# A change to a kernel

A Trainium2 kernel in raw Bass. Each change is traced through the code before it is run; then its result is given, and at the end why.

## The inputs

From the reference program:

~~~python
D_MODEL = 1024
BATCH = 1
SEQ = 128
DEPTH = 2
DEC_BATCH = 1
DEC_SEQ = 256
PAST_LEN = 128
GRID_W = 64
N_HEADS = 4
DK = D_MODEL // 8
DV = D_MODEL // 4
DK_TOT = N_HEADS * DK
DV_TOT = N_HEADS * DV
GATE_RANK = 16
GATE_TAU = 16.0
CHUNK = 64
N_GLA = (DEPTH + 1) // 2
N_MLSTM = DEPTH // 2
GLA_IN = 2 * DK_TOT + 2 * DV_TOT + 2 * GATE_RANK
MLSTM_IN = 2 * DK_TOT + 2 * DV_TOT + 4 * N_HEADS
N_GROUPS = 4
EXPERTS_PER_GROUP = 8
N_EXPERTS = N_GROUPS * EXPERTS_PER_GROUP
D_EXPERT = D_MODEL // 4
TOP_K_IN_GROUP = 2
DN_ALPHA = (2.0 * DEPTH) ** 0.25
DN_BETA = (8.0 * DEPTH) ** -0.25
LN_EPS = 1e-5
kernel_name = "hybrid_gla_mlstm_hmoe_diffusion_step"
F32 = jnp.float32
~~~

The reference program's inputs, by name, type and shape:

~~~text
x_prompt: float32 [1, 128, 1024]
x_sample: float32 [1, 256, 1024]
state_gla_S: float32 [1, 1, 2, 4, 128, 256]
state_mlstm_C: float32 [1, 1, 2, 4, 128, 256]
state_mlstm_n: float32 [1, 1, 2, 4, 128]
state_mlstm_m: float32 [1, 1, 2, 4]
c: float32 [1, 1024]
c_ctx: float32 [1024]
gla_w_in: float32 [1, 1024, 3104]
gla_w_gate: float32 [1, 2, 16, 512]
gla_b_gate: float32 [1, 2, 512]
gla_norm_g: float32 [1, 1024]
gla_w_out: float32 [1, 1024, 1024]
mlstm_w_in: float32 [1, 1024, 3088]
mlstm_b_gates: float32 [1, 4, 4]
mlstm_norm_g: float32 [1, 1024]
mlstm_w_out: float32 [1, 1024, 1024]
adaln_w: float32 [2, 1024, 6144]
adaln_b: float32 [2, 6144]
ln_g: float32 [2, 2, 1024]
ln_b: float32 [2, 2, 1024]
moe_w_group: float32 [2, 1024, 4]
moe_b_group: float32 [2, 4]
moe_w_expert: float32 [2, 1024, 32]
moe_b_expert: float32 [2, 32]
moe_w_gate: float32 [2, 32, 1024, 256]
moe_w_up: float32 [2, 32, 1024, 256]
moe_w_down: float32 [2, 32, 256, 1024]
~~~

## The kernel

This version passes the check below. Parts that the changes do not touch are left out, as marked.

~~~python
from contextlib import ExitStack
import numpy as np
import concourse.bass as bass
from concourse import mybir
F32 = mybir.dt.float32
BF16 = mybir.dt.bfloat16
I32 = mybir.dt.int32
ALU = mybir.AluOpType
ACT = mybir.ActivationFunctionType
AX = mybir.AxisListType.X
P = 128
D = 1024
KD = D // P
DEPTH = 2
N_CTX, N_LAT = 128, 256
N = N_CTX + N_LAT
NT = N // P
# ... lines 18 to 26 left out
NE = NGRP * EPG
# ... lines 28 to 31 left out
CAP = 64
NS = 2 * N
NSP = NS + CAP
MAXJ = N // CAP - 1
MAXL = (NS - 1) // CAP
SC = NS // P
G = 2
PIECE = 2048
NPAIR = NE // G
FAR = NE * CAP
BLOCKS = N // CAP
# ... lines 43 to 66 left out
AT = {what: divmod(n, 3) for n, what in enumerate(PIECES)}
EXP_AT = [AT["exp", l, 0, 0][0] for l in range(DEPTH)]
assert all(AT["exp", l, 0, 0][1] == 0 and EXP_AT[l] % G == 0 for l in range(DEPTH))
MOD_BANK = {(0, 0): 2, (0, 1): 3, (0, 2): 4, (1, 0): 4, (1, 1): 4, (1, 2): 4}
AFTER = ((0, 3), (1, 0), (1, 3))
OUT_K = (4, 2, 2)
PIECE_OF = (0, 0, 0, 0, 1, 1, 2, 2)
OUT_BANK = (0, 1, 6, 7, 2, 3)
# ... lines 75 to 80 stand in the diff
X_SLOT = (2, 1, 0)
SC_FIRST = -(-(N + CAP) // P)
EARLY_SUMS, HIDDEN_SUMS, VALUE_SUMS = ((1, 0), (1, 1), (2, 1)), ((2, 0),), ((0, 0), (0, 1))
N_STATES = (10, 4)
FILL = (((), (3,), (5,), (6, 7)), (2, 4))
CHAIN = {(1, 0): (2, 3, 4, 5), (1, 1): (5, 4, 3, 2), (0, 0): (0, 1), (0, 1): (1, 0)}
# ... lines 87 to 92 stand in the diff
        for lat, d in chain:
            if s < len(chain[lat, d]):
                out.append((lat, d, s, chain[lat, d][s], (not lat) or s < len(chain[lat, d]) - 1))
# ... lines 96 to 106 left out
def backbone_step(nc, A, O):
    ctx = ExitStack()
    with ctx:
# ... lines 110 to 113 left out
        bank = [ctx.enter_context(nc.psum_tensor(f"bank{i}", [P, 512], F32)) for i in range(8)]
# ... lines 115 to 152 left out
        cb = sb("cb", [P, KD, 2])
# ... lines 154 to 172 left out
        ROWS = 2 * 2 * D
        REGION = 19372 + D + ROWS
        region = sb("region", [P, REGION])
        gate_row = region[:, REGION - ROWS:REGION - 2 * D].rearrange("p (a b) -> p a b", a=2)
        ln_row = region[:, REGION - 2 * D:REGION].rearrange("p (a b) -> p a b", a=2)
        taken = {"mix": 0, "moe": 0}
        def part(stage, *dims):
            size = int(np.prod(dims))
            a = taken[stage]
            taken[stage] += size
            assert taken[stage] <= REGION, (stage, taken)
            v = region[:, a:a + size]
            if len(dims) == 2:
                v = v.rearrange("p (a b) -> p a b", a=dims[0])
            if len(dims) == 3:
                v = v.rearrange("p (a b c) -> p a b c", a=dims[0], b=dims[1])
            if len(dims) == 4:
                v = v.rearrange("p (a b c d) -> p a b c d", a=dims[0], b=dims[1], c=dims[2])
            return v
        oT = part("mix", KD, N)
        early = oT.rearrange("p a b -> p (a b)")
        slot_i = early[:, 0:NS].bitcast(I32)
        post = early[:, 2 * NS:2 * NS + 3 * HALF].rearrange("p (a b) -> p a b", a=3)
# ... lines 196 to 235 left out
        mst = sb("mst", [H, 2, 2, 5])
        decr = sb("decr", [H, 2, NT])
        cols = sb("cols", [P, 18, H])
# ... lines 239 to 245 stand in the diff
        htok = part("moe", NT, D)
        ysb = part("moe", 2, D)
        cwp = part("moe", N)
        ctmp = part("moe", N)
        sg = part("moe", DE)
        hid = part("moe", DE)
        hidT = part("moe", FE, G * CAP)
        xs = part("moe", KD, G * CAP)
# ... lines 254 to 262 left out
        e4 = part("moe", NT, NGRP, EPG)
        es = part("moe", NT, EPG)
        esc = part("moe", NT, EPG)
        eoh = part("moe", 2, NT, EPG)
        o12 = part("moe", 2, NT, NE)
        prod = part("moe", 2, NT, NE)
        early_i = early[:, NS:NS + NPAIR + NE].bitcast(I32)
# ... lines 270 to 273 left out
        slt = part("moe", NT, NE)
        assert taken["moe"] <= REGION - ROWS, taken
# ... lines 276 to 279 left out
        xrows = [htok[:, t, :] for t in range(NT)] + [ysb[:, s, :] for s in range(2)] + [xlast]
# ... lines 281 to 283 left out
        hi, mid, lo = bf(htok[:, 0, 0:HALF]), bf(htok[:, 0, HALF:D]), bf(htok[:, 1, 0:HALF])
        onehot = bf(htok[:, 1, HALF:HALF + N_LAT // 2])
        cwc = htok[:, 1, HALF + P:HALF + 2 * P]
        wlat = htok[:, 1, HALF + 2 * P:HALF + 2 * P + 1]
# ... lines 288 to 296 left out
        S = {n: sem(n) for n in (
            "small_in", "c_in", "state_in", "consts", "sc_zero", "silu_c", "mod_sb", "mod_cols", "mod_ready", "h_a", "h_d", "gate_ps", "gate_ev", "glr_in",
            "bias_in", "gate_st", "tokens_in", "rows_in", "z_acc", "ln_var", "ln_std", "ln_coef", "hat_a", "hat_d", "turn_a", "turn_d",
            "ht_a", "ht_d", "x_new", "y_a", "y_d",
# ... lines 301 to 305 left out
            "cw_ready", "cw_step", "comb_done", "acc_done", "xs_ready", "gu_ready", "sg_ready", "hid_ready", "ht_ready", "ht_sb", "ya_ready", "yb_ready", "ya_sb", "yb_sb", "y_cut", "y_rest",
# ... lines 307 to 315 left out
        X = [{n: sem(f"x{n}{l}") for n in ("l0", "l1", "l2", "xs", "u0", "gu", "sg", "hid", "ht", "hts", "yb", "yas", "ybs", "cw", "cb")} for l in range(DEPTH)]
# ... lines 317 to 334 left out
        def _(sp):
# ... lines 336 to 341 left out
            for what in PIECES:
# ... lines 343 to 367 left out
                p0 = l * NE // G
# ... lines 369 to 371 left out
                def up_weights(i):
# ... lines 373 to 377 left out
                    else:
                        sp.wait_ge(S["gu_ready"], i + p0)
                    for u in range(G):
                        bring(i, u, 1)
                def down_weights(i):
                    if not (isinstance(i, int) and i == 0):
                        sp.wait_ge(S["yb_ready"], i + p0)
# ... lines 385 to 404 left out
                sp.wait_ge(S["gu_ready"], 1 + p0)
# ... lines 406 to 409 left out
                sp.wait_ge(S["gu_ready"], 2 + p0)
# ... lines 411 to 420 left out
                n_ext = sp.value_load(xlisti[0:1, 2 * MAXL:2 * MAXL + 1], min_val=0, max_val=MAXL)
                with sp.If(n_ext > 0):
                    with sp.Fori(0, n_ext) as i:
                        e = sp.value_load(xlisti[0:1, bass.ds(i, 1)], min_val=0, max_val=NE - 1)
                        for j, freed in enumerate(("u0", "gu", "yb")):
                            sp.wait_ge(X[l][freed], i + 1)
                            sp.dma_start(ring[:, 0, X_SLOT[j], :],
# ... lines 428 to 437 stand in the diff
        def _(pool):
            steps = [0]
            def own(ins):
# ... lines 441 to 445 left out
            def store_gate(l, y):
                n = l * MROUNDS + 1 + y
                pool.wait_ge(S["mod_sb"], n + 1)
                for i in range(2):
                    c = 2 * y + i
                    pool.dma_start(gate_store[2 * l + y, :, i * HALF:(i + 1) * HALF], modrow[c * P // CT:c * P // CT + 2, :])\
                        .then_inc(S["gate_st"], 16)
            def bring_rows(x):
                pool.wait_ge(S["gate_st"], 32 * (x + 1))
                pool.dma_start(gate_row[:, :, :], gate_store[x:x + 1].broadcast_to([P, 2, D])).then_inc(S["rows_in"], 16)
# ... lines 456 to 464 stand in the diff
            def gather_rows(l):
                pool.wait_ge(S["h_out"], 16 * NT * (l + 1))
                for n, group in enumerate(ROW_GROUPS):
# ... lines 468 to 503 left out
            own(pool.iota(slot_i[:, :], pattern=[[1, NS]], base=0, channel_multiplier=0))
# ... lines 505 to 508 left out
            for j in range(MAXJ):
                ins = pool.memset(jcap[:, j, :], float(CAP * (j + 1)))
# ... lines 511 to 514 left out
            col_i, e_i = early_i[:, 0:NPAIR], early_i[:, NPAIR:NPAIR + NE]
            own(pool.iota(col_i, pattern=[[G * CAP, NPAIR]], base=0, channel_multiplier=1))
            own(pool.tensor_copy(colq[:, :], col_i))
            own(pool.tensor_copy(colw[0:CAP, :], colq[0:CAP, 0:1]))
            own(pool.tensor_scalar(colw[CAP:P, :], colq[CAP:P, 0:1], float(-CAP), None, ALU.add))
# ... lines 520 to 523 left out
            own(pool.iota(e_i, pattern=[[CAP, NE]], base=0, channel_multiplier=0))
# ... lines 525 to 534 left out
            for l in range(DEPTH):
# ... lines 536 to 553 left out
                if l == 0:
# ... lines 555 to 567 left out
                    pool.wait_ge(S["acc_done"], 1)
# ... lines 569 to 580 left out
        def _(pe):
# ... lines 582 to 711 left out
            def attend_mlstm(h):
# ... lines 713 to 758 left out
                def inter(s):
                    for d in range(2):
# ... lines 761 to 765 left out
                        if t < NT - 1:
                            den(d, slice(0, P), t, left, src)
                        ins = main(d, slice(0, P), t, left, src, False)
# ... lines 769 to 776 left out
            def chain(h, inter, fill):
# ... lines 778 to 782 left out
                for s in range(4):
# ... lines 784 to 787 left out
                    for lat in (1, 0):
# ... lines 789 to 803 left out
                        for i, (d, n) in enumerate(make):
# ... lines 805 to 807 left out
                        for d, n in make:
                            (bk, col), _ = places[n_ds[0] - base]
                            q = slice((n % 2) * CH, (n % 2 + 1) * CH)
# ... lines 811 to 814 left out
            def out_products(l, t, y, ks):
                b = bank[OUT_BANK[2 * t + y]]
                for k in ks:
# ... lines 818 to 820 left out
                    ins = mm(b[:, :], oT[:, k, t * P:(t + 1) * P], w[:, at * HALF:(at + 1) * HALF], k == 0, k == KD - 1)
# ... lines 822 to 824 left out
                    if t == NT - 1:
                        if k in (3, 5, 7):
                            read_pieces.append(j) if k == KD - 1 else ins.then_inc(used[j], 1)
# ... lines 828 to 834 stand in the diff
            def logits(l, t):
                w = NGRP + NE
                c = slice(t * w, (t + 1) * w)
# ... lines 838 to 892 left out
            def gather(l):
                add_input(l, EARLY_SUMS)
                for n, group in enumerate(ROW_GROUPS):
# ... lines 896 to 898 left out
                    for b in group:
                        for t in range(NT):
                            ins = mm(bank[6][:, b:b + 1], sel[:, t, b * P:(b + 1) * P], tokid[:, t:t + 1], t == 0, t == NT - 1)
# ... lines 902 to 924 left out
            def up_half(j, sig=None, places=None):
                if places is None:
                    places = [ring[:, u, j, :] for u in range(G)]
                for k in range(j * KD // 2, (j + 1) * KD // 2):
                    for u in range(G):
                        at = (k - j * KD // 2) * 2 * DE
                        ins = pe.matmul(bank[6][u * CAP:(u + 1) * CAP, :], xs[:, k, u * CAP:(u + 1) * CAP],
                                        places[u][:, at:at + 2 * DE], start=k == 0, stop=k == KD - 1, skip_group_check=True)
                        if sig is not None and k == (j + 1) * KD // 2 - 1:
                            ins.then_inc(sig, 1)
                return ins
            def turn_hidden(sig):
                for f in range(FE):
                    ins = pe.transpose(bank[7][:, f * P:(f + 1) * P], hid[:, f * P:(f + 1) * P], ident[:, :])
                ins.then_inc(sig, 1)
            def down(y, sig, slot=2, turned=hidT):
                for f in range(FE):
                    for u in range(G):
                        w = ring[:, u, slot, f * D + y * D // 2:f * D + (y + 1) * D // 2]
                        ins = pe.matmul(bank[6 + y][u * CAP:(u + 1) * CAP, :], turned[:, f, u * CAP:(u + 1) * CAP], w,
                                        start=f == 0, stop=f == FE - 1, skip_group_check=True)
                ins.then_inc(sig, 1)
# ... lines 947 to 956 stand in the diff
                    for t in (1, 2):
                        for part in (hi, mid, lo):
                            pe.matmul(bank[2 * t + y][:, :], onehot[:, (t - 1) * P:t * P], part[:, c], start=False, stop=False, skip_group_check=True)
                    ins = pe.matmul(bank[y][:, :], cwc, ysb[:, 0, c], start=False, stop=False, skip_group_check=True)
                ins.then_inc(sig, 1)
            def add_input(l, sums):
                for t, y in sums:
                    pe.wait_ge(S["x_new"], NT * 2 * l + t + 1)
                    pe.matmul(bank[2 * t + y][:, :], alpha_i[:, :], xtok[:, t, y * HALF:(y + 1) * HALF],
                              start=True, stop=False, skip_group_check=True)
            def extra_up(j, sig):
                for k in range(j * KD // 2, (j + 1) * KD // 2):
                    at = (k - j * KD // 2) * 2 * DE
                    for u in range(2):
                        ins = pe.matmul(bank[6][u * CAP:(u + 1) * CAP, 0:DE], xs[:, k, 0:CAP], ring[:, 0, X_SLOT[j], at + u * DE:at + (u + 1) * DE],
                                        start=k == 0, stop=k == KD - 1, skip_group_check=True)
                ins.then_inc(sig, 1)
            def extra_down(sig):
                for f in range(FE):
                    for y in range(2):
                        w = ring[:, 0, X_SLOT[2], f * D + y * HALF:f * D + (y + 1) * HALF]
                        ins = pe.matmul(bank[7][y * CAP:(y + 1) * CAP, :], hidT[:, f, CAP:2 * CAP], w,
# ... lines 979 to 992 stand in the diff
                assert not read_pieces
                at = lambda i: i * 16 + 16 * (g0 // G + 1)
                def up_first(i):
                    steady = not isinstance(i, int) or i > 1
                    pe.wait_ge(S["xs_ready"], i + (p0 + 1))
                    if steady:
                        pe.wait_ge(S["hid_ready"], i + p0)
                    if steady or i == 1:
                        pe.wait_ge(S["ya_sb"], i + p0 - (1 if steady else 0))
# ... lines 1002 to 1008 left out
                def turn_step(i):
                    pe.wait_ge(S["hid_ready"], i + (p0 + 1))
                    if not (isinstance(i, int) and i == 0):
                        pe.wait_ge(S["yb_sb"], i + p0)
                    pe.sem_inc(used[1], G)
                    turn_hidden(S["ht_ready"])
                def down_step(i):
                    pe.wait_ge(S["ht_sb"], i + (p0 + 1))
                    for u in range(G):
                        pe.wait_ge(landed[u][2], at(i))
                    if not (isinstance(i, int) and i == 0):
                        pe.wait_ge(S["hid_ready"], i + (p0 + 2))
                    down(0, S["ya_ready"])
                    down(1, S["yb_ready"])
                def add_step(i):
                    pe.wait_ge(S["cw_ready"], i + (l * (NPAIR - 1) + 1))
                    add_parts(S["comb_done"])
                    pe.sem_inc(used[2], G)
# ... lines 1027 to 1036 left out
                with pe.Fori(2, NPAIR - 1) as i:
# ... lines 1038 to 1042 left out
                up_first(NPAIR - 1)
                turn_step(NPAIR - 2)
                up_second(NPAIR - 1)
                add_step(NPAIR - 3)
                pe.wait_ge(S["ht_sb"], p0 + NPAIR - 1)
                pe.wait_ge(S["hid_ready"], p0 + NPAIR)
                pe.sem_inc(used[1], G)
                turn_hidden(S["ht_ready"])
                pe.sem_inc(X[l]["gu"], 1)
                for u in range(G):
                    pe.wait_ge(landed[u][2], at(NPAIR - 2))
                down(0, S["ya_ready"])
                pe.wait_ge(S["ht_sb"], p0 + NPAIR)
# ... lines 1056 to 1058 left out
                pe.wait_ge(S["ya_sb"], p0 + NPAIR - 1)
                down(0, S["ya_ready"], 0, turned=hidT_last)
                pe.wait_ge(S["yb_sb"], p0 + NPAIR - 1)
                pe.sem_inc(X[l]["u0"], 1)
                down(1, S["yb_ready"], 0, turned=hidT_last)
# ... lines 1064 to 1075 stand in the diff
                        pe.wait_ge(X[l]["l0"], i * 16 + 16)
                        extra_up(0, X[l]["u0"])
                        pe.wait_ge(X[l]["l1"], i * 16 + 16)
                        extra_up(1, X[l]["gu"])
                        pe.wait_ge(X[l]["hid"], i + 1)
                        turn_hidden(X[l]["ht"])
                        pe.wait_ge(X[l]["hts"], i + 1)
                        pe.wait_ge(X[l]["l2"], i * 16 + 16)
# ... lines 1084 to 1092 stand in the diff
                    for i in range(KD):
                        mod_piece(0, i)
                    pe.wait_ge(S["consts"], N_CONST)
                    mod_turn(0, 0)
# ... lines 1097 to 1107 left out
                    for d in range(2):
                        if d == 1:
                            pe.wait_ge(S["gate_ev"], H)
                        for h in range(H):
                            r = slice(h * 2 * RANK, (h + 1) * 2 * RANK)
# ... lines 1113 to 1126 left out
                if l == 1:
                    pe.wait_ge(S["ml_consts"], 3 + 2)
                    pe.wait_ge(S["rows_ready"], 1)
                    for y, r in enumerate((urow, ulr, mir)):
# ... lines 1131 to 1143 left out
                pe.sem_inc(S["heads_done"], 1)
                out_projection(l)
                route(l)
# ... lines 1147 to 1157 stand in the diff
        @block.scalar
        def _(act):
            act.wait_ge(S["c_in"], 16)
# ... lines 1161 to 1256 left out
            def row_weights(h):
# ... lines 1258 to 1261 left out
                for d in range(2):
                    if h >= 1:
                        act.wait_ge(S["am_ready"], 2 * H + 2 * h + d - 1)
                    for t in range(NT):
                        ins = f(expd[:, d, t * P:(t + 1) * P], spread[b][:, d, 0, t * P:(t + 1) * P], ACT.Exp, scale=-1.0,
# ... lines 1267 to 1287 stand in the diff
                ins.then_inc(S["y_a"], 1)
            def modulate(ks):
                for k in ks:
# ... lines 1291 to 1306 left out
            for l in range(DEPTH):
# ... lines 1308 to 1329 left out
                else:
# ... lines 1331 to 1347 left out
                    for y, r in enumerate((wrow, einr)):
# ... lines 1349 to 1366 left out
                for t in range(NT):
                    hat(2 * l, t)
                    keep_hat(2 * l, t)
# ... lines 1370 to 1379 left out
                for s in range(SC):
                    for q in range(2):
                        free(f(xg[:, 4 * q:4 * q + 4, s * P:(s + 1) * P], pj()[:, :].rearrange("p (a c) -> p a c", a=4), ACT.Copy))
                    if s == SC_FIRST - 1:
                        act.wait_ge(S["pj_free"], n_pj[0])
                        act.sem_inc(S["xg_first"], 1)
# ... lines 1386 to 1388 left out
                act.sem_inc(S["xg_ready"], 1)
                e0 = l * NE
                p0 = l * NE // G
                def gate(i):
                    act.wait_ge(S["gu_ready"], i + (p0 + 1))
                    f(sg, bank[6][:, 0:DE], ACT.Silu).then_inc(S["sg_ready"], 1)
                def keep_hidden(i, place=hidT):
                    act.wait_ge(S["ht_ready"], i + (p0 + 1))
                    f(place.rearrange("p a b -> p (a b)"), bank[7][:, 0:FE * P], ACT.Copy).then_inc(S["ht_sb"], 1)
                def cut_rows(i):
                    first = isinstance(i, int) and i == 0
                    if not first:
                        act.wait_ge(S["comb_done"], i + p0)
                    for y in range(2):
                        c = slice(y * HALF, (y + 1) * HALF)
                        act.wait_ge(S[("ya_sb", "yb_sb")[y]], i + (p0 + 1))
                        f(hi[:, c], ysb[:, 1, c], ACT.Copy).then_inc(S["y_cut"], 1)
                    for y in range(2):
                        c = slice(y * HALF, (y + 1) * HALF)
                        act.wait_ge(S["y_rest"], i * 2 + (2 * l * (NPAIR - 1) + y + 1))
                        f(mid[:, c], ysb[:, 1, c], ACT.Copy).then_inc(S["y_cut"], 1)
# ... lines 1410 to 1413 left out
                with act.Fori(2, NPAIR - 1) as i:
# ... lines 1415 to 1417 left out
                keep_hidden(NPAIR - 2)
                gate(NPAIR - 1)
                keep_hidden(NPAIR - 1, hidT_last)
                cut_rows(NPAIR - 2)
                act.wait_ge(S["lists"], l + 1)
                n_ext = act.value_load(xlisti[0:1, 2 * MAXL:2 * MAXL + 1], min_val=0, max_val=MAXL)
                with act.If(n_ext > 0):
                    with act.Fori(0, n_ext) as i:
                        act.wait_ge(X[l]["gu"], i + 2)
                        f(sg[CAP:P], bank[6][0:CAP, 0:DE], ACT.Silu).then_inc(X[l]["sg"], 1)
# ... lines 1428 to 1444 stand in the diff
            def own(ins):
                steps[0] += 1
                ins.then_inc(S["dve_step"], 1)
                dve.wait_ge(S["dve_step"], steps[0])
            def behind(ins):
                steps[0] += 1
                return ins.then_inc(S["dve_step"], 1)
            def catch_up():
                dve.wait_ge(S["dve_step"], steps[0])
# ... lines 1454 to 1460 left out
            def mod_columns(l, r):
                n = l * MROUNDS + r + 1
                dve.wait_ge(S["mod_cols"], n)
                c = slice(r * 2 * KD, (r + 1) * 2 * KD)
# ... lines 1465 to 1469 left out
                dve.sem_inc(S["mod_ready"], 1)
# ... lines 1471 to 1476 left out
            def fold(x):
                l, p = AFTER[x]
                scale, shift = (mod[:, l, i * KD:(i + 1) * KD, :] for i in (p + 1, p))
                behind(dve.tensor_tensor(cg[:, :, :], scale, lng[:, x, :].unsqueeze(2).broadcast_to([P, KD, 2]), ALU.mult))
                own(dve.tensor_tensor(cb[:, :, :], scale, lnb[:, x, :].unsqueeze(2).broadcast_to([P, KD, 2]), ALU.mult))
                own(dve.tensor_tensor(cb[:, :, :], cb[:, :, :], shift, ALU.add))
            def joined(x, t, y):
                s = 0 if t == 0 else 1
                c = slice(y * HALF, (y + 1) * HALF)
                b = bank[OUT_BANK[2 * t + y] if x % 2 == 0 else 2 * t + y]
                if x % 2 == 0:
                    dve.wait_ge(S["z_acc"], x // 2 * 2 * NT + 2 * t + y + 1)
                    own(dve.tensor_tensor(ztok[:, t, c], b[:, :], gate_row[:, s, c], ALU.mult))
                    own(dve.scalar_tensor_tensor(out=ztok[:, t, c], in0=xtok[:, t, c], scalar=ALPHA, in1=ztok[:, t, c], op0=ALU.mult, op1=ALU.add))
                    own(dve.bn_stats(lstat[:, t, y, :], ztok[:, t, c]))
                else:
                    behind(dve.bn_stats(lstat[:, t, y, :], b[:, :]))
                    if y == 1:
                        catch_up()
# ... lines 1496 to 1502 stand in the diff
                z = ztok[:, t, HALF:D] if x % 2 == 0 else bank[2 * t + 1][:, :]
                if x < 3:
                    dve.tensor_scalar(ztok[:, t, HALF:D], z, lmv[:, t, 0:1], lstd[:, t:t + 1], ALU.subtract, ALU.mult)\
                        .then_inc(S["hat_d"], 1)
                else:
                    own(dve.scalar_tensor_tensor(out=ztok[:, t, HALF:D], in0=z, scalar=lmv[:, t, 0:1],
                                                 in1=ln_row[:, 0, HALF:D], op0=ALU.subtract, op1=ALU.mult))
                    dve.scalar_tensor_tensor(out=xtok[:, t, HALF:D], in0=ztok[:, t, HALF:D], scalar=lstd[:, t:t + 1],
                                             in1=ln_row[:, 1, HALF:D], op0=ALU.mult, op1=ALU.add).then_inc(S["y_d"], 1)
# ... lines 1512 to 1518 stand in the diff
                ins.then_inc(S["ht_d"], 1)
            def states(l, h, n_ds, between):
                step = 0
                for lat, d, s, n, more in chain_steps(l):
# ... lines 1523 to 1545 left out
                    if l == 1 and last:
                        behind(dve.tensor_copy(nfin[:, d * H + h:d * H + h + 1], sfin[:, h % 2, d, DV:DV + 1]))
            def head_stats(l, h):
                n = l * H + h
                for t in range(NT):
                    src = bank[2 + t // 2][:, t % 2 * DV:(t % 2 + 1) * DV] if l == 0 else num[:, t, :]
                    behind(dve.bn_stats(hstat[:, t, :], src))
                catch_up()
# ... lines 1554 to 1568 left out
            def denominators(h, d):
# ... lines 1570 to 1574 left out
                if d == 0:
                    dve.sem_inc(S["rd_ready"], 1)
# ... lines 1577 to 1584 left out
            def gates(y):
# ... lines 1586 to 1600 left out
                dve.sem_inc(S["gate_d"], 1)
# ... lines 1602 to 1614 left out
            for l in range(DEPTH):
# ... lines 1616 to 1628 left out
                else:
                    dve.wait_ge(S["pj_free"], N_PJ_L0 + 1)
                    own(dve.tensor_tensor(graw[0:H], graw[0:H], bgt[:, :].unsqueeze(2).broadcast_to([H, 4, N]), ALU.add))
                    dve.sem_inc(S["exp_in"], 1)
# ... lines 1633 to 1671 left out
                    dve.sem_inc(S["exp_in"], 1)
# ... lines 1673 to 1695 left out
                for h in range(H):
                    b = h % 2
                    if l == 0:
# ... lines 1699 to 1719 left out
                        dve.sem_inc(S["fin_state"], 1)
# ... lines 1721 to 1728 left out
                    else:
# ... lines 1730 to 1744 left out
                        dve.sem_inc(S["fin_state"], 1)
# ... lines 1746 to 1749 left out
                if l == 1:
                    dve.sem_inc(S["fin_state"], 1)
# ... lines 1752 to 1778 left out
                dve.sem_inc(S["gexp_in"], 1)
# ... lines 1780 to 1788 left out
                dve.sem_inc(S["gexp_in"], 1)
# ... lines 1790 to 1811 left out
                for n, group in enumerate(ROW_GROUPS):
# ... lines 1813 to 1822 left out
                    dve.sem_inc(S["slots"], 1)
# ... lines 1824 to 1850 left out
                dve.sem_inc(S["diag_ready"], 1)
                e0 = l * NE
                p0 = l * NE // G
                def take(off, u):
                    return dve.tensor_copy(xs[:, :, u * CAP:(u + 1) * CAP], xg[:, :, bass.ds(off, CAP)])
                def bring_x(i):
# ... lines 1857 to 1859 left out
                    if not (isinstance(i, int) and p0 + i == 0):
                        dve.wait_ge(S["gu_ready"], i + p0)
# ... lines 1862 to 1882 left out
                dve.sem_inc(S["list_col"], 1)
                def keep_hidden(i):
                    dve.wait_ge(S["sg_ready"], i + (p0 + 1))
# ... lines 1886 to 1890 left out
                def keep_y(i):
                    first = isinstance(i, int) and i == 0
                    dve.wait_ge(S["cw_step"], i * 5 + 5 * (p0 + 1))
                    dve.wait_ge(S["ya_ready"], i + (p0 + 1))
                    if not first:
                        dve.wait_ge(S["comb_done"], i + p0)
                    gated(bank[6][:, :], 0).then_inc(S["ya_sb"], 1)
                    dve.wait_ge(S["yb_ready"], i + (p0 + 1))
                    gated(bank[7][:, :], 1).then_inc(S["yb_sb"], 1)
                def cut_y(i):
                    c0 = l * (NPAIR - 1)
                    dve.tensor_scalar(onehot, cwp[:, P:N], 0.0, None, ALU.is_gt)
                    dve.tensor_copy(cwc, cwp[:, 0:P])
                    for y in range(2):
                        c = slice(y * HALF, (y + 1) * HALF)
                        dve.wait_ge(S["y_cut"], i * 4 + (4 * c0 + y + 1))
                        dve.tensor_tensor(ysb[:, 1, c], ysb[:, 1, c], hi[:, c], ALU.subtract).then_inc(S["y_rest"], 1)
                    last = isinstance(i, int) and i == NPAIR - 2
                    if not last:
                        pair_weights(i + 1)
                    for y in range(2):
                        c = slice(y * HALF, (y + 1) * HALF)
                        dve.wait_ge(S["y_cut"], i * 4 + (4 * c0 + y + 3))
                        ins = dve.tensor_tensor(lo[:, c], ysb[:, 1, c], mid[:, c], ALU.subtract)
# ... lines 1915 to 1917 left out
                def keep_last_y():
                    for y, (got, done) in enumerate((("ya_ready", "ya_sb"), ("yb_ready", "yb_sb"))):
                        c = slice(y * HALF, (y + 1) * HALF)
                        dve.wait_ge(S[got], p0 + NPAIR)
                        for s in (1, 0):
                            ins = dve.tensor_tensor(ylast[s][:, c], bank[6 + y][:, :], gate_row[:, s, c], ALU.mult)
                        ins.then_inc(S[done], 1)
                def weights(col, step, done):
                    dve.tensor_copy(pcol[:, :], col).then_inc(step, 1)
                    dve.wait_ge(step, done + 1)
                    dve.scalar_tensor_tensor(out=cwp, in0=qrow[:, 0, :], scalar=pcol[:, 0:1], in1=qrow[:, 2, :],
# ... lines 1929 to 1931 left out
                    dve.wait_ge(step, done + 3)
                    return dve.tensor_tensor(cwp, cwp, ctmp, ALU.add)
                def pair_weights(i):
                    done = i * 5 + 5 * p0
                    weights(colq[:, bass.ds(i, 1)], S["cw_step"], done).then_inc(S["cw_step"], 1)
                    dve.wait_ge(S["cw_step"], done + 4)
                    dve.tensor_reduce(wlat, cwp[:, P:N], AX, ALU.add).then_inc(S["cw_step"], 1)
                dve.wait_ge(S["list_row"], l + 1)
                own(dve.tensor_copy(xlist[:, 0:MAXL], bank[7][:, 0:MAXL]))
                own(dve.tensor_scalar(xlist[:, MAXL:2 * MAXL], bank[7][:, MAXL:2 * MAXL], float(NS), None, ALU.add))
                behind(dve.tensor_copy(xlisti[:, 0:2 * MAXL], xlist[0:1, :]))
                behind(dve.tensor_copy(xlisti[:, 2 * MAXL:2 * MAXL + 1], xcount[:, :]))
                own(dve.tensor_scalar(colx[:, :], xlist[:, 0:MAXL], float(CAP), colw[:, 0:1], ALU.mult, ALU.add))
                own(dve.scalar_tensor_tensor(out=colx[:, :], in0=bank[7][:, 2 * MAXL:3 * MAXL], scalar=float(FAR // CAP), in1=colx[:, :],
                                             op0=ALU.mult, op1=ALU.add))
                dve.sem_inc(S["lists"], 1)
# ... lines 1948 to 1955 left out
                with dve.Fori(2, NPAIR - 1) as i:
                    keep_hidden(i)
                    bring_x(i + 1)
                    keep_y(i - 1)
                    cut_y(i - 1)
                keep_hidden(NPAIR - 1)
# ... lines 1962 to 1967 stand in the diff
                        off = dve.value_load(xlisti[0:1, bass.ds(i + MAXL, 1)], min_val=0, max_val=NS)
                        dve.wait_ge(X[l]["gu"], i + 1)
# ... lines 1970 to 2003 stand in the diff
           adaln_w, adaln_b, ln_g, ln_b,
           moe_w_group, moe_b_group, moe_w_expert, moe_b_expert, moe_w_gate, moe_w_up, moe_w_down):
    import concourse.bacc as bacc
# ... lines 2007 to 2027 left out
    for w in (gla_w_out, mlstm_w_out):
        for q in range(G_OUT):
            w_out.append(rows(w[0], slice(q * HALF, (q + 1) * HALF)))
# ... lines 2031 to 2060 left out
    ins = {
        "xT": np.concatenate([tokens(x_prompt[0]), tokens(x_sample[0])], 2),
        "cT": tokens(np.stack([np.asarray(c_ctx), np.asarray(c[0])])),
        "wgate": wgate.reshape(P, 2, DK),
        "wgt": np.stack([rows(mlstm_w_in[0], r_[go + H * y:go + H * (y + 1)]).reshape(P, KD, H) for y in range(4)]),
        "st_gla": np.asarray(state_gla_S[0, 0]).reshape(2 * H, DK, DV).transpose(1, 0, 2),
# ... lines 2067 to 2075 left out
    ins = {n: np.ascontiguousarray(a) for n, a in ins.items()}
# ... lines 2077 to 2083 left out
~~~

## The check

Each version is built for the chip and then run in the instruction-level simulator with its race detector on. The run must end, and the outputs must be finite and agree with the reference within bounds. A version can fail by a data race, a semaphore race, a deadlock, NaN or inf, wrong values, a read of memory that it has not written, or a refusal by the build. The simulator fills memory that was never written with NaN and refuses most reads of bytes that still belong to an earlier tile. The race detector takes semaphore waits and drains, with what follows from them, as order. Queue order serves between TensorE's matmuls and transposes, except in the row-tile case below; on another engine it does not order a compute instruction's write after an earlier compute instruction's read, whatever the distance. It also counts as data races, when nothing orders them, two engines on one PSUM bank and 32-partition quadrant, reads included; two matmuls from different row tiles of one tiling mode into one bank and quadrant; and two Pool instructions in which different Q7 cores both read or both write the same 16 partitions, the cores being counted from each operand's start partition. A wait on an engine's compute instruction covers its earlier compute instructions. Most reads of SBUF or PSUM bytes last written under another tensor's name are refused, padding included.

## Change 1, to the kernel above

~~~diff
--- before.py
+++ after.py
@@ -75,6 +75,7 @@
 TURN_BANK = (3, 5)
 HAT_BANK = (6, 2, 4)
 LAST_BANK = (6, 7, 0)
+ADDED = (1, 2, 0)
 OUT_FILL = {(1, 0): ((0, (0, 1)),), (1, 1): ((0, (2, 3)),), (1, 2): ((1, (0, 1)),), (2, 1): ((1, (2, 3)),), (3, 1): ((0, (4, 5)),)}
 HALF = D // 2
 ROW_GROUPS = ((0,), (1, 2), (3, 4, 5))
@@ -87,6 +88,10 @@
 CHAIN_ML = {(1, 0): (1, 2), (1, 1): (2, 1), (0, 0): (0,), (0, 1): (0,)}
 def states_before(l, h):
     return N_STATES[0] * H * l + N_STATES[l] * h
+def order(x):
+    return ADDED if x % 2 else tuple(range(NT))
+def turn_of(x, t):
+    return x * NT + order(x).index(t)
 def chain_steps(l):
     chain, out = (CHAIN, CHAIN_ML)[l], []
     for s in range(4):
@@ -239,7 +244,9 @@
         nfin = sb("nfin", [P, 2 * H])
         mfin = sb("mfin", [H, 2])
         xg = part("moe", KD, NSP)
-        sel = part("moe", NT * NS // 2).bitcast(BF16).rearrange("p (a b) -> p a b", a=NT)
+        onehots = part("moe", NT * NS // 2)
+        sel = onehots.bitcast(BF16).rearrange("p (a b) -> p a b", a=NT)
+        gate_x = onehots[:, 0:2 * HALF].rearrange("p (a b) -> p a b", a=2)
         xlast = part("moe", D)
         diag = part("moe", 4, NT, P)
         qrow = part("moe", 4, N)
@@ -428,10 +435,10 @@
                                          A["w_moe"][bass.ds((e + l * NE) * 3 + j, 1)].rearrange("a p n -> p (a n)"))\
                               .then_inc(X[l][f"l{j}"], 16)
                 sp.wait_ge(used[2], g0 + NE)
-            for t in range(NT):
-                sp.wait_ge(S["y_d"], t + 1)
+            for i, t in enumerate(order(3)):
+                sp.wait_ge(S["y_d"], i + 1)
                 sp.dma_start(O["y_hi"][:, t, :], xtok[:, t, HALF:D]).then_inc(S["y_out"], 16)
-                sp.wait_ge(S["y_a"], t + 1)
+                sp.wait_ge(S["y_a"], i + 1)
                 sp.dma_start(O["y_lo"][:, :, t * P:(t + 1) * P], hT[:, 0:KD // 2, t * P:(t + 1) * P]).then_inc(S["y_out"], 16)
             sp.wait_ge(S["y_out"], 16 * 2 * NT)
         @block.gpsimd
@@ -456,9 +463,9 @@
                 pool.dma_start(ln_row[:, :, :], A["lnrows"][x:x + 1].broadcast_to([P, 2, D])).then_inc(S["rows_in"], 16)
             def affine(x):
                 pool.wait_ge(S["rows_in"], 32 * (x + 1))
-                for t in range(NT):
-                    pool.wait_ge(S["hat_a"], x * NT + t + 1)
-                    pool.wait_ge(S["hat_d"], x * NT + t + 1)
+                for t in order(x):
+                    pool.wait_ge(S["hat_a"], turn_of(x, t) + 1)
+                    pool.wait_ge(S["hat_d"], turn_of(x, t) + 1)
                     own(pool.tensor_tensor(xtok[:, t, :], ztok[:, t, :], ln_row[:, 0, :], ALU.mult))
                     own(pool.tensor_tensor(xtok[:, t, :], xtok[:, t, :], ln_row[:, 1, :], ALU.add))
                     pool.sem_inc(S["x_new"], 1)
@@ -828,7 +835,7 @@
             def turn_hat(x, t):
                 for y in range(2):
                     b = bank[OUT_BANK[2 * t + y] if x % 2 == 0 else HAT_BANK[t] + y]
-                    pe.wait_ge(S[("hat_a", "hat_d")[y]], x * NT + t + 1)
+                    pe.wait_ge(S[("hat_a", "hat_d")[y]], turn_of(x, t) + 1)
                     for k in range(4):
                         ins = pe.transpose(b[:, k * P:(k + 1) * P], ztok[:, t, (4 * y + k) * P:(4 * y + k + 1) * P], ident[:, :])
                     ins.then_inc(S[("turn_a", "turn_d")[y]], 1)
@@ -947,10 +954,11 @@
             def add_pair(have, n, sig):
                 for y in range(2):
                     pe.wait_ge(have[y], n)
-                    for t in (1, 2, 0):
+                    for t in ADDED:
                         ins = pe.matmul(bank[2 * t + y][:, :], cwp[:, t * P:(t + 1) * P], ylast[min(t, 1)][:, y * HALF:(y + 1) * HALF],
                                         start=False, stop=False, skip_group_check=True)
-                ins.then_inc(sig, 1)
+                        if y == 1:
+                            ins.then_inc(sig, 1)
             def add_parts(sig):
                 for y in range(2):
                     c = slice(y * HALF, (y + 1) * HALF)
@@ -979,14 +987,14 @@
                                         start=f == 0, stop=f == FE - 1, skip_group_check=True)
                 ins.then_inc(sig, 1)
             def extra_add(lat, ctx, n, sig):
-                for t in (1, 2, 0):
+                for t in ADDED:
                     if t != 2:
                         pe.wait_ge(lat if t else ctx, n)
                     for y in range(2):
                         r = slice(y * CAP, (y + 1) * CAP)
-                        ins = pe.matmul(bank[2 * t + y][:, :], cwp[r, t * P:(t + 1) * P], ysb[r, min(t, 1), y * HALF:(y + 1) * HALF],
+                        ins = pe.matmul(bank[2 * t + y][:, :], cwp[r, t * P:(t + 1) * P], ysb[r, min(t, 1), 0:HALF],
                                         start=False, stop=False, skip_group_check=True)
-                ins.then_inc(sig, 1)
+                    ins.then_inc(sig, 1)
             def experts(l):
                 g0 = EXP_AT[l]
                 p0 = l * NE // G
@@ -1064,12 +1072,11 @@
                 pe.wait_ge(S["lists"], l + 1)
                 n_ext = pe.value_load(xlisti[0:1, 2 * MAXL:2 * MAXL + 1], min_val=0, max_val=MAXL)
                 add_step(NPAIR - 2)
-                add_pair((S["ya_sb"], S["yb_sb"]), NPAIR + p0, S["comb_done"])
+                add_pair((S["ya_sb"], S["yb_sb"]), NPAIR + p0, X[l]["cb"])
+                pe.sem_inc(S["comb_done"], 1)
                 for u in range(G):
                     pe.sem_inc(landed[u][2], 16)
                 pe.sem_inc(X[l]["yb"], 1)
-                pe.wait_ge(S["comb_done"], p0 + NPAIR)
-                pe.sem_inc(X[l]["cb"], 1)
                 with pe.If(n_ext > 0):
                     with pe.Fori(0, n_ext) as i:
                         pe.wait_ge(X[l]["xs"], i + 1)
@@ -1084,9 +1091,8 @@
                         extra_down(X[l]["yb"])
                         pe.wait_ge(X[l]["cw"], i * 4 + 4)
                         extra_add(X[l]["yas"], X[l]["ybs"], i + 1, X[l]["cb"])
-                        pe.wait_ge(X[l]["cb"], i + 2)
+                pe.wait_ge(S["acc_done"], l + 1)
                 pe.sem_inc(used[2], G)
-                pe.sem_inc(S["acc_done"], 1)
             pe.wait_ge(S["silu_c"], 1)
             for l in range(DEPTH):
                 if l == 0:
@@ -1147,11 +1153,11 @@
                 gather(l)
                 experts(l)
                 if l == 0:
-                    for t in range(NT):
+                    for t in order(1):
                         turn_hat(1, t)
                 else:
-                    for t in range(NT):
-                        pe.wait_ge(S["hat_a"], 3 * NT + t + 1)
+                    for t in order(3):
+                        pe.wait_ge(S["hat_a"], turn_of(3, t) + 1)
                         for k in range(4):
                             ins = pe.transpose(bank[LAST_BANK[t]][:, k * P:(k + 1) * P], ztok[:, t, k * P:(k + 1) * P], ident[:, :])
                         ins.then_inc(S["turn_a"], 1)
@@ -1267,21 +1273,21 @@
                                 bias=cols[:, d * NT + t, h:h + 1])
                     ins.then_inc(S["weight_ready"], 1)
             def hat(x, t):
-                act.wait_ge(S["ln_var"], x * NT + t + 1)
+                act.wait_ge(S["ln_var"], turn_of(x, t) + 1)
                 f(lstd[:, t:t + 1], lmv[:, t, 1:2], ACT.Sqrt, bias=epst[:, 0:1]).then_inc(S["ln_std"], 1)
-                act.wait_ge(S["ln_coef"], x * NT + t + 1)
+                act.wait_ge(S["ln_coef"], turn_of(x, t) + 1)
                 z = ztok[:, t, 0:HALF] if x % 2 == 0 else bank[2 * t][:, :]
                 f(ztok[:, t, 0:HALF], z, ACT.Identity, scale=lstd[:, t:t + 1], bias=lnb_t[:, t:t + 1])\
                     .then_inc(S["hat_a"], 1)
             def keep_hat(x, t):
                 s = 0 if t == 0 else 1
                 b = bank[OUT_BANK[2 * t] if x % 2 == 0 else HAT_BANK[t]]
-                act.wait_ge(S["turn_a"], x * NT + t + 1)
+                act.wait_ge(S["turn_a"], turn_of(x, t) + 1)
                 for k in range(4):
                     ins = f(hT[:, k, t * P:(t + 1) * P], b[:, k * P:(k + 1) * P], ACT.Identity, scale=cg[:, k, s:s + 1], bias=cb[:, k, s:s + 1])
                 ins.then_inc(S["ht_a"], 1)
             def last_rows(t):
-                act.wait_ge(S["turn_a"], 3 * NT + t + 1)
+                act.wait_ge(S["turn_a"], turn_of(3, t) + 1)
                 for k in range(4):
                     ins = f(hT[:, k, t * P:(t + 1) * P], bank[LAST_BANK[t]][:, k * P:(k + 1) * P], ACT.Identity,
                             scale=lng[:, 3, k:k + 1], bias=lnb[:, 3, k:k + 1])
@@ -1428,17 +1434,21 @@
                         act.wait_ge(X[l]["ht"], i + 1)
                         f(hidT[:, :, CAP:P], bank[7][:, 0:FE * P].rearrange("p (a b) -> p a b", a=FE)[:, :, CAP:P], ACT.Copy).then_inc(X[l]["hts"], 1)
                 if l == 0:
-                    for t in range(NT):
-                        hat(1, t)
-                        if t >= 1:
-                            keep_hat(1, t - 1)
-                    keep_hat(1, NT - 1)
+                    a, b, c = order(1)
+                    hat(1, a)
+                    hat(1, b)
+                    keep_hat(1, a)
+                    hat(1, c)
+                    keep_hat(1, b)
+                    keep_hat(1, c)
                 else:
-                    for t in range(NT):
-                        hat(3, t)
-                        if t >= 1:
-                            last_rows(t - 1)
-                    last_rows(NT - 1)
+                    a, b, c = order(3)
+                    hat(3, a)
+                    hat(3, b)
+                    last_rows(a)
+                    hat(3, c)
+                    last_rows(b)
+                    last_rows(c)
         @block.vector
         def _(dve):
             steps = [0]
@@ -1496,7 +1506,7 @@
                 if y == 1:
                     dve.bn_aggr(lmv[:, t, :], lstat[:, t, :, :].rearrange("p a b -> p (a b)")).then_inc(S["ln_var"], 1)
             def hat(x, t):
-                dve.wait_ge(S["ln_std"], x * NT + t + 1)
+                dve.wait_ge(S["ln_std"], turn_of(x, t) + 1)
                 own(dve.reciprocal(lstd[:, t:t + 1], lstd[:, t:t + 1]))
                 dve.scalar_tensor_tensor(out=lnb_t[:, t:t + 1], in0=lmv[:, t, 0:1], scalar=-1.0, in1=lstd[:, t:t + 1],
                                          op0=ALU.mult, op1=ALU.mult).then_inc(S["ln_coef"], 1)
@@ -1512,7 +1522,7 @@
             def keep_hat(x, t):
                 s = 0 if t == 0 else 1
                 b = bank[OUT_BANK[2 * t + 1] if x % 2 == 0 else HAT_BANK[t] + 1]
-                dve.wait_ge(S["turn_d"], x * NT + t + 1)
+                dve.wait_ge(S["turn_d"], turn_of(x, t) + 1)
                 for k in range(4):
                     ins = dve.tensor_scalar(hT[:, 4 + k, t * P:(t + 1) * P], b[:, k * P:(k + 1) * P], cg[:, 4 + k, s:s + 1],
                                             cb[:, 4 + k, s:s + 1], ALU.mult, ALU.add)
@@ -1962,6 +1972,10 @@
                 keep_y(NPAIR - 2)
                 cut_y(NPAIR - 2)
                 keep_last_y()
+                for y in range(2):
+                    r, c = slice(y * CAP, (y + 1) * CAP), slice(y * HALF, (y + 1) * HALF)
+                    behind(dve.tensor_copy(gate_x[r], gate_row[r, :, c]))
+                catch_up()
                 n_ext = dve.value_load(xlisti[0:1, 2 * MAXL:2 * MAXL + 1], min_val=0, max_val=MAXL)
                 with dve.If(n_ext > 0):
                     with dve.Fori(0, n_ext) as i:
@@ -1970,34 +1984,35 @@
                         take(off, 0).then_inc(X[l]["xs"], 1)
                         dve.wait_ge(X[l]["sg"], i + 1)
                         dve.tensor_tensor(hid[CAP:P], sg[CAP:P], bank[6][CAP:P, 0:DE], ALU.mult).then_inc(X[l]["hid"], 1)
-                        dve.wait_ge(X[l]["cb"], i + 1)
+                        dve.wait_ge(X[l]["cb"], i * NT + NT)
                         weights(colx[:, bass.ds(i, 1)], X[l]["cw"], i * 4).then_inc(X[l]["cw"], 1)
                         dve.wait_ge(X[l]["yb"], i + 2)
                         for s, done in ((1, X[l]["yas"]), (0, X[l]["ybs"])):
-                            for y in range(2):
-                                r, c = slice(y * CAP, (y + 1) * CAP), slice(y * HALF, (y + 1) * HALF)
-                                ins = dve.tensor_tensor(ysb[r, s, c], bank[7][r, :], gate_row[r, s, c], ALU.mult)
-                            ins.then_inc(done, 1)
+                            dve.tensor_tensor(ysb[:, s, 0:HALF], bank[7][:, :], gate_x[:, s, :], ALU.mult).then_inc(done, 1)
                 x = 2 * l + 1
                 if l == 0:
                     fold(x)
-                dve.wait_ge(S["acc_done"], l + 1)
                 dve.wait_ge(S["rows_in"], 32 * (x + 1))
                 dve.wait_ge(S["x_new"], NT * x)
-                joined(x, 0, 0)
-                joined(x, 0, 1)
-                joined(x, 1, 0)
-                hat(x, 0)
-                joined(x, 1, 1)
-                joined(x, 2, 0)
-                hat(x, 1)
-                joined(x, 2, 1)
+                a, b, c = order(x)
+                dve.wait_ge(X[l]["cb"], n_ext * NT + 1)
+                joined(x, a, 0)
+                joined(x, a, 1)
+                dve.wait_ge(X[l]["cb"], n_ext * NT + 2)
+                joined(x, b, 0)
+                hat(x, a)
+                joined(x, b, 1)
+                dve.wait_ge(X[l]["cb"], n_ext * NT + NT)
+                dve.sem_inc(S["acc_done"], 1)
+                joined(x, c, 0)
+                hat(x, b)
+                joined(x, c, 1)
                 if l == 0:
-                    keep_hat(x, 0)
-                hat(x, 2)
+                    keep_hat(x, a)
+                hat(x, c)
                 if l == 0:
-                    keep_hat(x, 1)
-                    keep_hat(x, 2)
+                    keep_hat(x, b)
+                    keep_hat(x, c)
 def kernel(x_prompt, x_sample, state_gla_S, state_mlstm_C, state_mlstm_n, state_mlstm_m, c, c_ctx,
            gla_w_in, gla_w_gate, gla_b_gate, gla_norm_g, gla_w_out,
            mlstm_w_in, mlstm_b_gates, mlstm_norm_g, mlstm_w_out,
~~~

### Trace

1. The diff, in order.
- `ADDED = (1, 2, 0)`, `order(x)` and `turn_of(x, t)` are new. `TURN_BANK`, `HAT_BANK` and `LAST_BANK = (6, 7, 0)` are unchanged context.
- `gate_x`: a view of 1024 floats at the start of `sel`'s bytes.
- SP output: counts `y_d`/`y_a` by position.
- Pool `affine`, PE `turn_hat`, ACT and DVE `hat`/`keep_hat`, `last_rows`: counts through `turn_of`.
- `add_pair`: three increments instead of one.
- `extra_add`: three increments, and `ysb` columns 0:HALF.
- `experts`: `comb_done` becomes a `sem_inc`, two waits on `comb_done`/`cb` go, and PE now waits on `acc_done`.
- PE's last turns, ACT's tail and DVE's tail: order 1, 2, 0.
- DVE: `gate_x` copies, `cb` thresholds by NT, and DVE increments `acc_done`.

2. Counts of `turn_of`. x=0: 0,1,2. x=1: t=1→3, t=2→4, t=0→5. x=2: 6,7,8. x=3: t=1→9, t=2→10, t=0→11. ACT, DVE, PE and Pool all walk odd x in `order(x)`, so `ln_var`, `ln_std`, `ln_coef`, `hat_a`, `hat_d`, `turn_a` and `turn_d` match their waits. `add_input` waits `NT * 2 * l + t + 1`, i.e. 1..3 or 7..9, which belong to affine(0) and affine(2), both in natural order. Hidden waits on `ht_a`/`ht_d` are not printed.

3. `gate_x` space and writers. NT*NS//2 = 3*768/2 = 1152 floats, and 1024 fit. `gate_x[r]` is [64, 2, 512] and `gate_row[r, :, c]` is [64, 2, 512]. Is it written before it is read? The copies use `behind` and then `catch_up()`, before the extras. Does PE still read `sel`? DVE has by then waited on `yb_ready` of the last pair, issued by PE after `gather(l)`. All views belong to tensor `region`, so the name is the same. Whether `hidT_last` or `ylast` share those bytes is in left-out lines.

4. `ysb` in the extras. DVE writes all 128 partitions, `ysb[:, s, 0:HALF]`, from `bank[7]` times `gate_x`. Partitions 0-63 carry gate half 0 and 64-127 gate half 1. PE reads `ysb[r, min(t,1), 0:HALF]` into bank 2t+y. The values are the former ones at another address, and one PSUM input is legal on VectorE.

5. `cb` counts. `add_pair` at y=1 increments after t=1, t=2, t=0, giving 3. For t=1, y=0 was issued earlier, so both banks 2 and 3 are done at 1. Extra i=0: DVE waits 3, and after `extra_add` the count is 6. i=1 waits 6. The last trip at n_ext=11 leaves 36. The tail waits n_ext*3+1, +2, +3: with n_ext=0, 1, 2, 3. At +1 the last addition into banks 2,3 has landed, at +2 banks 4,5, at +3 banks 0,1. `joined(x, 1)` reads 2,3, `joined(x, 2)` 4,5, `joined(x, 0)` 0,1. Consistent.

6. `comb_done` by `sem_inc`. The Trainium skill's PSUM page says a sequencer increment can fire while a matmul is in flight. Can a wait be met by the wrong one? The largest printed wait in a layer is p0+NPAIR-2, in `cut_rows` and `keep_y`. The `sem_inc` follows `add_pair`'s wait for `ya_sb` of `keep_last_y`, which DVE issues after `keep_y(NPAIR-2)` passed that value. The next wait is p0+1 of the next layer, which needs that layer's own step. No printed wait is ambiguous.

7. `acc_done`. PE waits l+1 and then `pe.sem_inc(used[2], G)`. DVE increments after `hat(x, a)`, which needs ACT's `ln_std` only; ACT needs `ln_var` from DVE. PE is not in that chain, so no cycle appears. All additions are complete through `cb` before the increment, and DVE's `gate_x` reads are covered through `yas`/`ybs` and `cb`.

8. Turns at x=1. HAT_BANK[t] is 2 for t=1, 4 for t=2, 6 for t=0. Turning t=1 writes banks 2,3, whose last readers are `hat(1,1)` on ACT (bank 2) and DVE (bank 3). PE waits `hat_a` and `hat_d` at 4. Turning t=2 writes 4,5 after both hats at 5. Turning t=0 writes 6,7, last used by the experts, whose readers finished before `cb` reached its final value. In this layer the new order takes each tile's own banks, so nothing still needed is overwritten.

9. Turns at x=3. LAST_BANK gives t=1→7, t=2→0, t=0→6. PE now runs t=1, 2, 0. The second trip is `pe.wait_ge(S["hat_a"], turn_of(3, t) + 1)` = 11, then four transposes into `bank[0]`. Who still holds bank 0? Accumulator 2*t+y with t=0, y=0 is bank 0.
- DVE's `joined(3, 0, 0)` reads bank 0 before `hat(3, 2)`, so that read is ordered before `hat_a` = 11.
- ACT's `hat(3, 0)` reads `z = ... bank[2 * t][:, :]`, bank 0, as the source of the normalised lower half. ACT order is hat(1), hat(2), last_rows(1), hat(0).

10. Does anything order that ACT read before the transposes? The read waits `ln_coef` = 12 and its completion raises `hat_a` to 12. PE waits only 11, and the `acc_done` wait precedes any of this. Does anything order it after? Before it, ACT waits `turn_a` = 10 in `last_rows(1)`, the transposes into bank 7, not 11. `ln_coef` comes from DVE, which waits no `turn_a`. PE writing and ACT reading the same bank and all quadrants are unordered. In the old order t=2 came last, waiting `hat_a` = 12, after the `hat_a` of t=0 at 10, so bank 0 was free; the new order loses that.

11. Consequence. PE has only its queue in front of bank 0 once `hat_a` is 11. ACT still has `last_rows(1)` and the wait for statistics of t=0 before it. The transposes may well land first, and tile 0 would then be normalised from tile 2's values. The bank rule of the PSUM page also names a TensorE write against a ScalarE read of one bank and quadrant as a collision.

12. Remaining places. Bank 7 for t=1: its last reader is DVE's extras or `keep_last_y`, covered by `yas`/`ybs` or `yb_sb`. SP output counts follow `order(3)` on both halves. `last_rows` reads LAST_BANK[t] at `turn_of` counts, consistent.

13. Weighing. The `gate_x`, `cb`, `comb_done` and `acc_done` changes hold on the printed lines. The unordered pair on bank 0 at x=3 exists on every run, whatever n_ext. The overwritten data could also give wrong values, but the race detector should name the pair first. The forecast is a data race between PE's transposes of tile 2 into bank 0 and ACT's `hat(3, 0)`.

Verdict before the run: it fails with a data race (chance of passing: 3 in 100).

### Result

The version failed with a data race.

~~~text
PsumBankConflict: PSUM bank conflict (core 0): Activation READ(bank0) and the earlier PE WRITE(bank0) both use PSUM bank 0, partitions 0-31, and nothing orders them: the earlier instruction is PE instruction #2672 and engine Activation is only synchronized with PE instructions through #2668.
Prior Instruction I-3430 :  PE Matmult out=[dt.float32@bank0_set+384:[[512, 128], [1, 128]]] in=[dt.float32@ident_set:[[128, 128], [1, 128]], dt.float32@zT_set+2432:[[3072, 128], [1, 128]]] start_tensor_calc=True stop_tensor_calc=True is_transpose=True tile_size=(128, 128) tile_position=(0, 0)  update:S[turn_a]++1
Current Instruction I-4198 : ACT Activation wait:S[ln_coef]>=12 out=[dt.float32@zT_set:[[3072, 128], [1, 512]]] in=[dt.float32@bank0_set:[[512, 128], [1, 512]], dt.float32@lnb_t_set:[[3, 128], [1, 1]], dt.float32@lstd_set:[[3, 128], [1, 1]], 0] func=ActivationFunctionType.Identity  update:S[hat_a]++1
~~~

## Trying a fix

Steps 9 and 10 found it. PE #2672, `ztok` offset 2432 into `bank0` at 384, is tile 2's last transpose; the `ln_coef` 12 read is `hat(3, 0)`. Tile 2 needs a bank freed by `hat_a` 11: bank 2, whose last reader, `hat(3, 1)`, gives 10.

~~~diff
--- before.py
+++ after.py
@@ -75,5 +75,5 @@
 TURN_BANK = (3, 5)
 HAT_BANK = (6, 2, 4)
-LAST_BANK = (6, 7, 0)
+LAST_BANK = (6, 7, 2)
 ADDED = (1, 2, 0)
 OUT_FILL = {(1, 0): ((0, (0, 1)),), (1, 1): ((0, (2, 3)),), (1, 2): ((1, (0, 1)),), (2, 1): ((1, (2, 3)),), (3, 1): ((0, (4, 5)),)}
~~~

PE's wait for `hat_a` 11 covers ACT's read of bank 2, and DVE's `bn_stats` on bank 2 ends before `ln_var` 10. DVE's later read for tile 1 is in bank 3. `last_rows` follows the same table, and banks 6 and 7 remain free. The remaining risk is a left-out use of `LAST_BANK`, or a fault in the last few instructions that the stop hid; both look small. Chance of passing: 93 in 100.

The patched version passed the check.

The run confirms that the bank entry was the fault: with tile 2 turned into bank 2 the check passes (not run on a chip). The patch cures it, because PE's unchanged wait now covers the last read of the bank it overwrites. It adds no wait and keeps the order 1, 2, 0 and the rest of the change. The printed code shows no other place to mend. Whether a left-out line uses `LAST_BANK` stays unseen.

## Why change 1 failed

The rule that decides the case is that two engines on one PSUM bank and quadrant need an order between them; the check states it, and so does the Trainium skill's PSUM page. Before the change, tile 2 was turned last, so its wait covered ACT's read of tile 0's bank. By that page a chip can be harmed too: a collision error and wrong reads if the two accesses overlap. If the transposes land first, the lower half of tile 0 is simply overwritten before it is read (not run).

The trace in hindsight. Steps 9 and 10 decided it: they name the write, the read, the bank and the waits.

Step 4 says "The values are the former ones at another address". That is true of half 1 only; half 0 keeps partitions 0-63 and columns 0:512 of `ysb`.

Step 8 has a false phrase: "the new order takes each tile's own banks". `HAT_BANK = (6, 2, 4)` sends tile 0 to banks 6 and 7, while its own are 0 and 1. The conclusion there holds, since 6 and 7 hold no accumulator.

The failure left the doubts on `gate_x`, the `cb` thresholds, `comb_done` and `acc_done` open, but the patched version keeps those edits and passes in the simulator. Step 3 left the overlap with `hidT_last` and `ylast` to unprinted lines, and step 2 left the `ht_a`/`ht_d` waits there.

To carry over. When a change reorders tiles that are read from and then rewritten into shared PSUM banks, recheck each fixed bank table against the new order: each write must be ordered, by a wait or by what follows from one, after the other engines' earlier accesses to that bank and quadrant.
